# A change to a kernel

A Trainium2 kernel in Tile for eight cores. Each change is traced through the code before it is run; then its result is given, and at the end why.

## The inputs

From the reference program:

~~~python
D_MODEL = 1024
BATCH = 1
SEQ = 128
DEPTH = 2
DEC_BATCH = 1
DEC_SEQ = 256
PAST_LEN = 128
GRID_W = 64
HEAD_DIM = 64
N_Q_HEADS = 8
N_KV_HEADS = 2
Q_PER_KV = N_Q_HEADS // N_KV_HEADS
Q_W = N_Q_HEADS * HEAD_DIM
KV_W = N_KV_HEADS * HEAD_DIM
CONV_CH = D_MODEL // 2
CONV_K = 31
CONV_PAD = CONV_K // 2
MIX_WIDTH = Q_W + CONV_CH
IN_COLS = Q_W + 2 * KV_W + 2 * CONV_CH
AXIS_PAIRS = HEAD_DIM // 4
ROPE_THETA = 10000.0
Q_BLOCK = 128
N_EXPERTS = 16
N_GROUPS = 4
EXPERTS_PER_GROUP = N_EXPERTS // N_GROUPS
TOP_K = 2
D_FF_EXPERT = 512
EPS = 1e-6
kernel_name = 'hybrid_diffusion_attn_conformer_moe_step'
_drawn_inputs = setup_float32
def setup_float32(seed: int = 0) -> dict:
    key = jax.random.key(0)
    ks = jax.random.split(key, 24)
    f32 = jnp.float32
    nrm = lambda k, shape, s: jax.random.normal(k, shape, f32) * s
    return {
        'x_prompt': nrm(ks[0], (BATCH, SEQ, D_MODEL), 1.0),
        'x_sample': nrm(ks[1], (DEC_BATCH, DEC_SEQ, D_MODEL), 1.0),
        'cache_k': nrm(ks[2], (DEC_BATCH, DEPTH, PAST_LEN, N_KV_HEADS, HEAD_DIM), 1.0),
        'cache_v': nrm(ks[3], (DEC_BATCH, DEPTH, PAST_LEN, N_KV_HEADS, HEAD_DIM), 1.0),
        'c': nrm(ks[4], (DEC_BATCH, D_MODEL), 1.0),
        'c_ctx': nrm(ks[5], (D_MODEL,), 1.0),
        'w_mod': nrm(ks[6], (DEPTH, D_MODEL, 6 * D_MODEL), 0.5 * D_MODEL ** -0.5),
        'b_mod': nrm(ks[7], (DEPTH, 6 * D_MODEL), 0.02),
        'norm1_g': 1.0 + nrm(ks[8], (DEPTH, D_MODEL), 0.02),
        'norm2_g': 1.0 + nrm(ks[9], (DEPTH, D_MODEL), 0.02),
        'w_in': nrm(ks[10], (DEPTH, D_MODEL, IN_COLS), D_MODEL ** -0.5),
        'q_norm_g': 1.0 + nrm(ks[11], (DEPTH, HEAD_DIM), 0.02),
        'k_norm_g': 1.0 + nrm(ks[12], (DEPTH, HEAD_DIM), 0.02),
        'conv_dw_w': nrm(ks[13], (DEPTH, CONV_K, CONV_CH), CONV_K ** -0.5),
        'conv_dw_b': nrm(ks[14], (DEPTH, CONV_CH), 0.02),
        'conv_ln_g': 1.0 + nrm(ks[15], (DEPTH, CONV_CH), 0.02),
        'conv_ln_b': nrm(ks[16], (DEPTH, CONV_CH), 0.02),
        'w_out': nrm(ks[17], (DEPTH, MIX_WIDTH, D_MODEL), MIX_WIDTH ** -0.5),
        'w_router': nrm(ks[18], (D_MODEL, N_EXPERTS), D_MODEL ** -0.5),
        'b_router': nrm(ks[19], (N_EXPERTS,), 0.01),
        'w_gate': nrm(ks[20], (DEPTH, N_EXPERTS, D_MODEL, D_FF_EXPERT), D_MODEL ** -0.5),
        'w_up': nrm(ks[21], (DEPTH, N_EXPERTS, D_MODEL, D_FF_EXPERT), D_MODEL ** -0.5),
        'w_down': nrm(ks[22], (DEPTH, N_EXPERTS, D_FF_EXPERT, D_MODEL), D_FF_EXPERT ** -0.5),
    }
def setup_float32(seed=0):
    import zlib
    import numpy as np
    out = dict(_drawn_inputs(seed))
    spreads = {}
    factors = {'norm1_g': 2.955,
     'q_norm_g': 8.0,
     'k_norm_g': 3.035,
     'conv_dw_b': 3.196,
     'conv_ln_g': 6.242,
     'conv_ln_b': 5.532,
     'cache_k': 8.0,
     'cache_v': 8.0}
    for name, (base, spread) in spreads.items():
        noise = np.random.default_rng([zlib.crc32(name.encode()), seed]).standard_normal(out[name].shape)
        drawn = base * np.exp(spread * noise) if base else spread * noise
        out[name] = __import__('jax').numpy.asarray(drawn.astype(out[name].dtype))
    for name, factor in factors.items():
        out[name] = (out[name] * factor).astype(out[name].dtype)
    return out
def setup_inputs():
    return {k: jnp.asarray(v).astype(jnp.bfloat16) for k, v in setup_float32(0).items()}
~~~

## The kernel

This version passes the check below. Parts that the changes do not touch are left out, as marked.

~~~python
import numpy as np
import concourse.bass as bass
from concourse import mybir
ALL = ("core_a", "core_b", "hbm")
F32 = mybir.dt.float32
BF = mybir.dt.bfloat16
FP = mybir.dt.float16
ALU = mybir.AluOpType
ACT = mybir.ActivationFunctionType
AX = mybir.AxisListType
GROUPS = [list(range(8))]
EPS = 1e-6
SYNC = mybir.DependencyInfo(mybir.DependencyClass.Sync, mybir.DependencyReason.DATA)
def input_shard_spec():
    return {
# ... lines 16 to 19 left out
        "w_mod": (None, ALL, None),
        "cache_k": (None, None, None, "core_a", None),
        "cache_v": (None, None, None, "core_a", None),
        "conv_dw_w": (None, None, ALL),
        "conv_dw_b": (None, ALL),
        "w_gate": (None, ALL, None, None),
        "w_up": (None, ALL, None, None),
        "w_down": (None, ALL, None, None),
    }
def _rope_tables():
# ... lines 30 to 33 left out
    c = np.stack([cos, cos], axis=2).reshape(256, 64).T
    s = np.stack([-sin, sin], axis=2).reshape(256, 64).T
# ... lines 36 to 47 left out
class Stream:
    pass
def kernel(tc, ins, outs):
    nc = tc.nc
    V, S, P, T = nc.vector, nc.scalar, nc.gpsimd, nc.tensor
    rope_dram = nc.inline_tensor(_rope_tables(), name="rope_tab")
    identb_dram = nc.inline_tensor(np.eye(128).astype(mybir.dt.np(BF)), name="identb_tab")
    mats_dram = nc.inline_tensor(np.stack([_perm(), _blockones()], axis=1).astype(mybir.dt.np(BF)), name="mats_tab")
    ORDER = {mybir.EngineType.PE, mybir.EngineType.Activation, mybir.EngineType.DVE, mybir.EngineType.SP}
    with (
        tc.sbuf_pool(name="const", bufs=1) as cp,
        tc.sbuf_pool(name="wts", bufs=1) as wp,
        tc.sbuf_pool(name="w2", bufs=2) as wp2,
        tc.sbuf_pool(name="act", bufs=1) as ap,
        tc.sbuf_pool(name="act2", bufs=2) as ap2,
        tc.psum_pool(name="psS", bufs=5) as ppS,
        tc.psum_pool(name="psP", bufs=3) as ppP,
        tc.manual_schedule(engines=ORDER),
# ... lines 66 to 71 stand in the diff
            for prev, c in reversed(chain):
                left -= c
                if left < 0:
                    if throttle:
# ... lines 76 to 87 stand in the diff
        load_wmod(0, ((0, 1), (1, 2)))
        vm_in = cp.tile([128, 128], BF, name="vm_in")
        S.dma_start(out=vm_in[0:96, :], in_=ins["b_mod"][:, :].rearrange("l (q p) -> (l q) p", p=128))
        S.dma_start(out=vm_in[96:112, :], in_=ins["norm1_g"][:, :].rearrange("l (k p) -> (l k) p", p=128))
        S.dma_start(out=vm_in[112:128, :], in_=ins["norm2_g"][:, :].rearrange("l (k p) -> (l k) p", p=128))
        identb = cp.tile([128, 128], BF, name="identb")
        nc.sync.dma_start(out=identb[:], in_=identb_dram[:, :])
        xin = cp.tile([48, 1024], BF, name="xin")
        nc.sync.dma_start(out=xin[0:32, :], in_=ins["x_sample"][0])
        nc.sync.dma_start(out=xin[32:48, :], in_=ins["x_prompt"][0])
        pid = nc.sync.partition_id()
        own = pid // 4
        oth = 1 - own
        wqkv, wab, wout, wgu, wdn = [None, None], [None, None], [None, None], [None, None], [None, None]
        def load_win(l):
            w = wqkv[l] = wp2.tile([128, 8, 320], BF, name="wqkv", tag="wqkv")
            wi = ins["w_in"][l]
            for dst, src in ((0, pid * 64), (64, 512 + own * 64), (128, 640 + own * 64),
                             (192, 640 + oth * 64), (256, 512 + oth * 64)):
# ... lines 107 to 135 stand in the diff
        rope = cp.tile([128, 2, 256], F32, name="rope")
        cwin = cp.tile([16, 2, 128], BF, name="cwin")
        P.memset(cwin[:], 0.0)
        ck = cp.tile([128, 2, 64], BF, name="ck")
        cv = cp.tile([128, 2, 64], BF, name="cv")
        wr = cp.tile([128, 8, 16], BF, name="wr")
        br_bf = cp.tile([32, 16], BF, name="br_bf")
        load_win(0)
        wload(mats[:], mats_dram[:, :, :], 0.28)
        for h in range(2):
# ... lines 146 to 164 stand in the diff
        P.memset(lnones[:], 1.0 / 512.0)
        epsc = cp.tile([128, 1], F32, name="epsc")
        P.memset(epsc[:], EPS)
        onec = cp.tile([128, 1], F32, name="onec")
        P.memset(onec[:], 1.0)
        def tile(pool, s, shape, dt, name):
            n = name + s.name
            return pool.tile(shape, dt, name=n, tag=n)
        def gather(dst, src, stream):
            with tc.collective(replica_groups=GROUPS, shared_outs=[dst], sems=1, stream=stream) as cc:
                inc = cc.remote_dma_broadcast_einops(dst, src, remote_sem=cc.sems[0], repeat="R p f -> S p R f")
                cc.wait_inc(cc.sems[0], inc, acquire=[dst])
        def alltoall(dst, src, stream, pattern="R p S f -> S p R f"):
            with tc.collective(replica_groups=GROUPS, shared_outs=[dst], sems=1, stream=stream) as cc:
                inc = cc.remote_dma_broadcast_einops(dst, src, remote_sem=cc.sems[0], rearrange=pattern)
                cc.wait_inc(cc.sems[0], inc, acquire=[dst])
        def sigmoid(out, x, tmp):
            S.activation(tmp, x, ACT.Exp, scale=-1.0)
            S.activation(tmp, tmp, ACT.Ln, bias=onec[0:tmp.shape[0]])
            S.activation(out, tmp, ACT.Exp, scale=-1.0)
        ce = cp.tile([128, 2], F32, name="ce")
        S.activation(ce[:], cin[:], ACT.Exp, scale=-1.0)
        V.tensor_scalar(out=ce[:], in0=ce[:], scalar1=1.0, scalar2=None, op0=ALU.add)
        V.reciprocal(out=ce[:], in_=ce[:])
        cT = cp.tile([128, 2], FP, name="cT")
        V.tensor_tensor(out=cT[:], in0=ce[:], in1=cin[:], op=ALU.mult)
        vmps = ppP.tile([128, 128], BF, name="ps", tag="ps")
        T.transpose(vmps[:], vm_in[:], identb[:])
        vm = cp.tile([128, 128], F32, name="vm")
        V.tensor_copy(out=vm[:, 96:128], in_=vmps[:, 96:128])
        V.tensor_scalar(out=vm[:, 0:96], in0=vmps[:, 0:96], scalar1=0.125, scalar2=None, op0=ALU.mult)
# ... lines 196 to 201 stand in the diff
                         start=True, stop=True)
            nm = "%d_%d" % (l, i0)
            ml = cp.tile([128, 8 * n, 2], F32, name="ml" + nm, tag="ml%d" % n)
            b0 = 48 * l + 8 * i0
# ... lines 206 to 212 stand in the diff
                if i0 <= i < i1:
                    t = cp.tile([128, 8, 2], F32, name="%s_%d" % (a, l))
                    V.scalar_tensor_tensor(out=t[:], in0=m[:, i - i0], scalar=1.0,
                                           in1=vm[:, off + 8 * l:off + 8 * l + 8].unsqueeze(2).to_broadcast([128, 8, 2]),
                                           op0=ALU.add, op1=ALU.mult)
                    mods[l][a] = t[:]
            for i, a in ((0, "sh1"), (2, "g1"), (3, "sh2"), (5, "g2")):
                if i0 <= i < i1:
                    mods[l][a] = m[:, i - i0]
        def bck(m, v, nt):
            return m[:, :, v:v + 1].to_broadcast([128, 8, nt])
        sS, sP = Stream(), Stream()
        sS.name, sS.nt, sS.N, sS.v, sS.pp, sS.rows = "S", 32, 256, 0, ppS, slice(0, 32)
# ... lines 226 to 233 stand in the diff
            for k in range(8):
                T.transpose(xps[:, k, :], xin[s.rows, 128 * k:128 * k + 128], identb[s.rows, s.rows])
            V.tensor_copy(out=s.x[:], in_=xps[:])
            s.z = []
            for l in range(2):
                z = cp.tile([128, s.N + 32], FP, name="z%s%d" % (s.name, l))
                P.memset(z[:], 0.0)
                s.z.append(z)
        def norm_mod(s, a, sh, out):
# ... lines 243 to 249 stand in the diff
            xa = tile(ap, s, [128, 8, nt], F32, "xa")
            V.tensor_tensor(out=xa[:], in0=s.x[:], in1=bck(a(), s.v, nt), op=ALU.mult)
            r = tile(ap, s, [128, nt], F32, "rn")
            S.activation(r[:], sps[:], ACT.Ln, bias=epsc[:])
            S.activation(r[:], r[:], ACT.Exp, scale=-0.5)
            V.tensor_tensor(out=xa[:], in0=xa[:], in1=r[:].unsqueeze(1).to_broadcast([128, 8, nt]), op=ALU.mult)
            V.tensor_tensor(out=out, in0=xa[:], in1=bck(sh(), s.v, nt), op=ALU.add)
        def norm1(s, l):
            h = tile(ap, s, [128, 8, s.nt], FP, "h")
# ... lines 259 to 283 stand in the diff
        V.tensor_copy(out=ident_t[:], in_=identb[:])
        ident = ident_t[:]
        gsel = cp.tile([2, 2, 128], BF, name="gsel")
        for e in range(2):
            V.tensor_copy(out=gsel[:, e, :], in_=identb[0:2, e:e + 1].to_broadcast([2, 128]))
# ... lines 289 to 334 stand in the diff
                T.matmul(q[:], lhsT=wqkv[l][:, k, c0:c1], rhs=s.hall[:, :, k, :], start=k == 0, stop=k == 7)
            return q
        def head_sumsq(s, sq, rows):
            sp_ = ps(s, [128, s.N])
            T.matmul(sp_[0:rows], lhsT=blk[0:rows, 0:rows], rhs=sq[0:rows], start=True, stop=True)
            return sp_
        def head_rsqrt(s, sp_, rows):
            r = tile(ap, s, [128, s.N], F32, "hr")
            S.activation(r[0:rows], sp_[0:rows], ACT.Ln, bias=epsc[0:rows])
            S.activation(r[0:rows], r[0:rows], ACT.Exp, scale=-0.5)
            return r
        def attention(s, l):
# ... lines 347 to 352 stand in the diff
            if isS:
                V.tensor_copy(out=kT[:, 0:128], in_=kTc[:, l, :])
            qk = proj(s, l, 0, 128)
            sq = tile(ap, s, [128, N], BF, "hsq")
            S.square(sq[:], qk[:])
            X = tile(ap, s, [128, N], FP, "X")
# ... lines 359 to 365 stand in the diff
                T.matmul(rot[:], lhsT=permh[:], rhs=X[:], start=True, stop=True)
            r = head_rsqrt(s, sp_, 128)
            vT = tile(ap, s, [nv, N], FP, "vT")
            S.copy(out=vT[:], in_=vp[:])
            abp = ps(s, [128, 8, nt])
            for k in range(8):
                T.matmul(abp[:], lhsT=wab[l][:, k, :], rhs=s.hall[:, :, k, :], start=k == 0, stop=k == 7)
            if isS:
                t1 = tile(ap, s, [128, N], F32, "t1")
                V.tensor_tensor(out=t1[:], in0=X[:], in1=Ct[:, l], op=ALU.mult)
                t2 = tile(ap, s, [128, N], F32, "t2")
                V.tensor_tensor(out=t2[:], in0=rot[:], in1=St[:, l], op=ALU.mult)
                V.tensor_tensor(out=t1[:], in0=t1[:], in1=t2[:], op=ALU.add)
                V.tensor_tensor(out=qT[:], in0=t1[0:64], in1=r[0:64], op=ALU.mult)
                V.tensor_tensor(out=kT[:, 128:384], in0=t1[hi], in1=r[hi], op=ALU.mult)
            else:
# ... lines 382 to 388 stand in the diff
                    T.transpose(vtp[:, t, :], vT[:, 128 * t:128 * t + 128], identh[0:64, 0:64])
                elif t == 0:
                    T.transpose(vtp[:].rearrange("p t d -> p (t d)"), vT[:], identh[:])
            sc = []
            for i in range(nq):
                sc.append(ps(s, [128, 128 * nk]))
                T.matmul(sc[i][:], lhsT=qT[:, 128 * i:128 * i + 128], rhs=kT[:], start=True, stop=True)
            mx = [tile(ap, s, [128, 1], F32, "mx%d" % i) for i in range(nq)]
            for i in range(nq):
                V.tensor_reduce(out=mx[i][:], in_=sc[i][:], axis=AX.X, op=ALU.max, negate=True)
            v = s.v_sb = tile(ap, s, [128, 2, 64], FP, "v")
            eb = tile(ap, s, [64, N], F32, "eb")
            sigmoid(eb[:], abp[hi].rearrange("p r t -> p (r t)"), eb[:])
            pe = [tile(ap, s, [128, 128 * nk], FP, "pe%d" % i) for i in range(nq)]
            sm = [tile(ap, s, [128, 1], F32, "sm%d" % i) for i in range(nq)]
            for i in range(nq):
                S.activation(pe[i][:], sc[i][:], ACT.Exp, bias=mx[i][:], accum_out=sm[i][:])
            S.copy(out=v[:], in_=vtp[:])
            for rr in range(2):
                V.tensor_tensor(out=s.z[l][64 * rr:64 * rr + 64, 15 - rr:15 - rr + N], in0=eb[:],
                                in1=abp[0:64].rearrange("p r t -> p (r t)"), op=ALU.mult)
# ... lines 410 to 416 stand in the diff
                T.matmul(cps[hi], lhsT=cdiag[:, l, j, :], rhs=s.z[l][:, 2 * j:2 * j + N], start=j == 0, stop=j == 15)
            S.activation(mix[hi].rearrange("p r t -> p (r t)"), cps[hi], ACT.Identity, bias=vt[hi, 46 + l:47 + l])
            pT = tile(ap, s, [128, nk, N], FP, "pT")
            for i in range(nq):
                pps = ps(s, [128, nk, 128], FP)
# ... lines 422 to 428 stand in the diff
                T.matmul(o[:], lhsT=vv, rhs=pT[:, t, :], start=t == 0, stop=t == nk - 1)
# ... lines 430 to 436 stand in the diff
            for j in range(8):
                T.matmul(lps[hi, 0, :], lhsT=lnones[hi], rhs=mixr[hi, j, :], start=j == 0, stop=j == 7)
            mean = tile(ap, s, [128, nt], F32, "mean")
            V.tensor_copy(out=mean[hi], in_=lps[hi, 0, :])
# ... lines 441 to 447 stand in the diff
            S.square(m2[hi], lps[hi, 0, :])
            V.tensor_tensor(out=m2[hi], in0=lps[hi, 1, :], in1=m2[hi], op=ALU.subtract)
            V.tensor_scalar(out=m2[hi], in0=m2[hi], scalar1=0.0, scalar2=None, op0=ALU.max)
            rl = tile(ap, s, [128, nt], F32, "rl")
            S.activation(rl[hi], m2[hi], ACT.Ln, bias=epsc[hi])
            S.activation(rl[hi], rl[hi], ACT.Exp, scale=-0.5)
            V.tensor_tensor(out=zn[hi], in0=zn[hi], in1=vt[hi, 48 + 8 * l:56 + 8 * l].unsqueeze(2).to_broadcast(shp), op=ALU.mult)
            mo = tile(ap, s, [128, 8, nt], FP, "mo")
            V.tensor_copy(out=mo[0:64], in_=mixr[0:64])
            V.tensor_tensor(out=zn[hi], in0=zn[hi], in1=rl[hi].unsqueeze(1).to_broadcast(shp), op=ALU.mult)
            V.tensor_tensor(out=zn[hi], in0=zn[hi], in1=vt[hi, 64 + 8 * l:72 + 8 * l].unsqueeze(2).to_broadcast(shp), op=ALU.add)
# ... lines 459 to 479 stand in the diff
            ko = proj(s, l, 256, 320)
            sq = tile(ap, s, [64, N], BF, "hsqo")
# ... lines 482 to 494 stand in the diff
            kv = tile(ap, s, [128, 2, 2, 64], BF, "kv")
            V.tensor_copy(out=kv[:, 0], in_=kps[:])
# ... lines 497 to 505 stand in the diff
            def t(shape, name):
                return tile(ap, s, shape, F32, name)
            sg = t([nt, 16], "sg")
            S.activation(sg[:], rps[:], ACT.Exp, scale=-1.0)
            V.tensor_scalar(out=sg[:], in0=sg[:], scalar1=1.0, scalar2=None, op0=ALU.add)
            V.reciprocal(out=sg[:], in_=sg[:])
            sb = t([nt, 16], "sb")
            V.tensor_tensor(out=sb[:], in0=sg[:], in1=br[0:nt], op=ALU.add)
            s4 = sb[:].rearrange("p (g e) -> p g e", e=4)
            pr = t([nt, 4, 6], "pr")
            V.tensor_tensor(out=pr[:, :, 0:3], in0=s4[:, :, 0:3], in1=s4[:, :, 1:4], op=ALU.add)
            V.tensor_tensor(out=pr[:, :, 3:5], in0=s4[:, :, 0:2], in1=s4[:, :, 2:4], op=ALU.add)
            V.tensor_tensor(out=pr[:, :, 5:6], in0=s4[:, :, 0:1], in1=s4[:, :, 3:4], op=ALU.add)
            gs = t([nt, 4], "gs")
            V.tensor_reduce(out=gs[:], in_=pr[:], axis=AX.X, op=ALU.max)
            gm = t([nt, 1], "gm")
            V.tensor_reduce(out=gm[:], in_=gs[:], axis=AX.X, op=ALU.max)
            off = t([nt, 4], "off")
            V.tensor_scalar(out=off[:], in0=gs[:], scalar1=gm[:], scalar2=-1.0e30, op0=ALU.is_lt, op1=ALU.mult)
            mk = t([nt, 16], "mk")
            V.tensor_tensor(out=mk[:].rearrange("p (g e) -> p g e", e=4), in0=s4,
                            in1=off[:].unsqueeze(2).to_broadcast([nt, 4, 4]), op=ALU.add)
            t8 = t([nt, 8], "t8")
            V.max(out=t8[:], in_=mk[:])
            gw = t([nt, 16], "gw")
            gsum = t([nt, 1], "gsum")
            V.scalar_tensor_tensor(out=gw[:], in0=mk[:], scalar=t8[:, 1:2], in1=sg[:], op0=ALU.is_ge, op1=ALU.mult,
                                   accum_out=gsum[:])
# ... lines 534 to 553 stand in the diff
            pend = None
            def post(c, gu):
                eg = tile(ap2, s, [128, N], F32, "eg")
                sigmoid(eg[:], gu[:, 0, :], eg[:])
                V.tensor_tensor(out=eg[:], in0=eg[:], in1=gu[:, 0, :], op=ALU.mult)
                V.tensor_tensor(out=hid[:, c, :], in0=eg[:], in1=gu[:, 1, :], op=ALU.mult)
            def gate(e):
                V.tensor_tensor(out=hid[:, 4 * e:4 * e + 4, :], in0=hid[:, 4 * e:4 * e + 4, :],
# ... lines 562 to 567 stand in the diff
                for j in range(2):
                    for k in range(8):
# ... lines 570 to 582 stand in the diff
                dp = ps(s, [128, 8, nt])
                for ef in range(8):
                    T.matmul(dp[:], lhsT=wdn[l][ef // 4][:, ef % 4, 128 * d:128 * d + 128], rhs=hid[:, ef, :],
                             start=ef == 0, stop=ef == 7)
                i, kk = d // 4, d % 4
# ... lines 588 to 606 stand in the diff
                for k in range(4):
                    T.transpose(yp[:, k, :], s.x[:, 4 * i + k, :], ident)
# ... lines 609 to 633 stand in the diff
~~~

## The check

Each version is built for the chip and then run in the instruction-level simulator with its race detector on. The run must end, and the outputs must be finite and agree with the reference within bounds. A version can fail by a data race, a semaphore race, a deadlock, NaN or inf, wrong values, a read of memory that it has not written, or a refusal by the build. The simulator fills memory that was never written with NaN and refuses most reads of bytes that still belong to an earlier tile. Tile gives a tile its slot at its first write; tiles of one tag take their slots in the order in which the code first writes them, while other ready work may be reordered; a deadlock over slots is found when the kernel is built. The race detector takes semaphore waits and drains, with what follows from them, as order. Queue order serves between TensorE's matmuls and transposes, except in the row-tile case below; on another engine it does not order a compute instruction's write after an earlier compute instruction's read, whatever the distance. It also counts as data races, when nothing orders them, two engines on one PSUM bank and 32-partition quadrant, reads included; two matmuls from different row tiles of one tiling mode into one bank and quadrant; and two Pool instructions in which different Q7 cores both read or both write the same 16 partitions, the cores being counted from each operand's start partition. A wait on an engine's compute instruction covers its earlier compute instructions. Most reads of SBUF or PSUM bytes last written under another tensor's name are refused, padding included.

## Change 1, to the kernel above

~~~diff
--- before.py
+++ after.py
@@ -66,6 +66,7 @@
     ):
         S.preload_act_table_set("natural_log_exp_and_others")
         chain = []
+        clock = [0.0, 1.5]
         def wload(out, in_, cost=1.57, throttle=True):
             d = nc.sync.dma_start(out=out, in_=in_)
             left = 3.2 - cost
@@ -76,12 +77,15 @@
                         tc.add_manual_dep(d.ins, prev.ins.name, SYNC, reason="bounded queue")
                     break
             chain.append((d, cost))
+            clock[1] = max(clock[1], clock[0]) + cost
+            return clock[1] + 2.2
         wmod = [None, None]
+        arrive = {}
         def load_wmod(l, pieces):
             if wmod[l] is None:
                 wmod[l] = wp.tile([128, 6144], BF, name="wmod%d" % l, tag="wmod")
             for i0, i1 in pieces:
-                wload(wmod[l][:, 1024 * i0:1024 * i1], ins["w_mod"][l, :, 1024 * i0:1024 * i1], 0.78 * (i1 - i0))
+                arrive["wmod", l] = wload(wmod[l][:, 1024 * i0:1024 * i1], ins["w_mod"][l, :, 1024 * i0:1024 * i1], 0.78 * (i1 - i0))
         cin = cp.tile([128, 2], BF, name="cin")
         S.dma_start(out=cin[:, 0:1], in_=ins["c"][:, :].rearrange("o p -> p o"))
         S.dma_start(out=cin[:, 1:2], in_=ins["c_ctx"][:].rearrange("(p o) -> p o", o=1))
@@ -107,29 +111,35 @@
                 wload(w[:, :, dst:dst + 64], wi[:, bass.ds(src, 64)].rearrange("(k p) c -> p k c", p=128), 0.73)
             w = wab[l] = wp2.tile([128, 8, 128], BF, name="wab", tag="wab")
             for half in range(2):
-                wload(w[:, :, 64 * half:64 * half + 64],
+                arrive["win", l] = wload(w[:, :, 64 * half:64 * half + 64],
                       wi[:, bass.ds(768 + 512 * half + pid * 64, 64)].rearrange("(k p) c -> p k c", p=128), 0.73)
         def load_wout(l):
             w = wout[l] = wp.tile([128, 8, 1024], BF, name="wout", tag="wout")
             for q in range(2):
                 for h in range(2):
-                    wload(w[64 * h:64 * h + 64, 4 * q:4 * q + 4, :],
+                    arrive["wout", l] = wload(w[64 * h:64 * h + 64, 4 * q:4 * q + 4, :],
                           ins["w_out"][l, 512 * h + 256 * q:512 * h + 256 * q + 256].rearrange("(s p) d -> p s d", p=64))
+        def load_gu(l, e):
+            if e == 0:
+                wgu[l], wdn[l] = [], []
+            w = wp.tile([128, 8, 2, 512], BF, name="wgu%d" % e, tag="wgu%d" % e)
+            for q in range(2):
+                for j, n in enumerate(("w_gate", "w_up")):
+                    arrive["gu", l, e] = wload(w[:, 4 * q:4 * q + 4, j, :],
+                                               ins[n][l, e, 512 * q:512 * q + 512].rearrange("(k p) f -> p k f", p=128))
+            wgu[l].append(w)
+        def load_dn(l, e):
+            w = wp.tile([128, 4, 1024], BF, name="wdn%d" % e, tag="wdn%d" % e)
+            for q in range(2):
+                arrive["dn", l, e] = wload(w[:, 2 * q:2 * q + 2, :],
+                                           ins["w_down"][l, e, 256 * q:256 * q + 256].rearrange("(f p) d -> p f d", p=128))
+            wdn[l].append(w)
         def load_experts(l):
-            wgu[l], wdn[l] = [], []
-            for e in range(2):
-                w = wp.tile([128, 8, 2, 512], BF, name="wgu%d" % e, tag="wgu%d" % e)
-                for q in range(2):
-                    for j, n in enumerate(("w_gate", "w_up")):
-                        wload(w[:, 4 * q:4 * q + 4, j, :],
-                              ins[n][l, e, 512 * q:512 * q + 512].rearrange("(k p) f -> p k f", p=128))
-                wgu[l].append(w)
-            for e in range(2):
-                w = wp.tile([128, 4, 1024], BF, name="wdn%d" % e, tag="wdn%d" % e)
-                for q in range(2):
-                    wload(w[:, 2 * q:2 * q + 2, :],
-                          ins["w_down"][l, e, 256 * q:256 * q + 256].rearrange("(f p) d -> p f d", p=128))
-                wdn[l].append(w)
+            for f in (load_gu, load_dn):
+                for e in range(2):
+                    f(l, e)
+        def arrived(*key):
+            return lambda: key in arrive and arrive[key] <= clock[0]
         mats = cp.tile([128, 2, 128], BF, name="mats")
         vt_in = cp.tile([80, 128], BF, name="vt_in")
         P.memset(vt_in[:], 0.0)
@@ -146,19 +156,15 @@
             wload(vt_in[44:46, 64 * h:64 * h + 64], (ins["q_norm_g"], ins["k_norm_g"])[h][:, :], 0.1)
         wload(vt_in[46:48, 64:128], ins["conv_dw_b"][:, :], 0.1)
         wload(vt_in[48:64, 64:128], ins["conv_ln_g"][:, :].rearrange("l (s p) -> (l s) p", p=64), 0.1)
-        wload(vt_in[64:80, 64:128], ins["conv_ln_b"][:, :].rearrange("l (s p) -> (l s) p", p=64), 0.1)
+        arrive["small",] = wload(vt_in[64:80, 64:128], ins["conv_ln_b"][:, :].rearrange("l (s p) -> (l s) p", p=64), 0.1)
         wload(rope[:], rope_dram[:, :, :], 0.76)
         for l in range(2):
             flat = ins["conv_dw_w"][l].flatten()
             wload(cwin[0:15, l, :], flat[0:1920].rearrange("(j c) -> j c", c=128), 0.1)
             wload(cwin[15:16, l, 0:64], flat[1920:1984].rearrange("(j c) -> j c", c=64), 0.1)
         wload(ck[:], ins["cache_k"][0, :, :, 0, :].rearrange("l t d -> t l d"), 0.2)
-        wload(cv[:], ins["cache_v"][0, :, :, 0, :].rearrange("l t d -> t l d"), 0.2)
-        load_wmod(0, ((2, 4), (4, 6)))
-        wload(wr[:], ins["w_router"][:, :].rearrange("(k p) e -> p k e", p=128), 0.45)
-        wload(br_bf[:], ins["b_router"][:].rearrange("(o e) -> o e", o=1).to_broadcast([32, 16]), 0.1)
-        load_wout(0)
-        load_experts(0)
+        arrive["small2",] = wload(cv[:], ins["cache_v"][0, :, :, 0, :].rearrange("l t d -> t l d"), 0.2)
+        ready = {}
         ones_bf = cp.tile([128, 128], BF, name="ones_bf")
         P.memset(ones_bf[:], 1.0 / 1024.0)
         lnones = cp.tile([128, 64], BF, name="lnones")
@@ -196,6 +202,7 @@
         mods = [dict(), dict()]
         def modulation(l, i0, i1):
             n = i1 - i0
+            yield 0, arrived("wmod", l)
             mps = ppS.tile([128, 8 * n, 2], F32, name="ps", tag="ps")
             for q in range(8 * n):
                 T.matmul(mps[:, q, :], lhsT=wmod[l][:, 1024 * i0 + 128 * q:1024 * i0 + 128 * q + 128], rhs=cT[:],
@@ -206,7 +213,8 @@
             V.tensor_tensor(out=ml[:], in0=mps[:], in1=vm[:, b0:b0 + 8 * n].unsqueeze(2).to_broadcast([128, 8 * n, 2]), op=ALU.add)
             mall = ap.tile([128, 8, 16 * n], F32, name="mall" + nm, tag="mall")
             gather(mall[:], ml[:].rearrange("p q v -> p (q v)"), "M")
-            yield 5.0
+            mods[l]["sent%d" % i0] = True
+            yield 0.2 * n, 3.5 + 0.2 * n
             m = cp.tile([128, n, 8, 2], F32, name="m" + nm)
             V.tensor_reduce(out=m[:].rearrange("p i k v -> p (i k v)"), in_=mall[:].rearrange("p r f -> p f r"), axis=AX.X, op=ALU.add)
             for i, a, off in ((1, "a1", 96), (4, "a2", 112)):
@@ -226,8 +234,6 @@
         sP.name, sP.nt, sP.N, sP.v, sP.pp, sP.rows = "P", 16, 128, 1, ppP, slice(32, 48)
         def ps(s, shape, dt=F32):
             return s.pp.tile(shape, dt, name="ps", tag="ps")
-        mod_a = modulation(0, 0, 2)
-        next(mod_a)
         for s in (sS, sP):
             s.x = cp.tile([128, 8, s.nt], F32, name="x" + s.name)
             xps = ps(s, [128, 8, s.nt], BF)
@@ -243,7 +249,7 @@
             nt = s.nt
             sq = tile(ap, s, [128, 8, nt], BF, "sq")
             S.square(sq[:], s.x[:])
-            yield 0.7
+            yield 0, 0.6
             sps = ps(s, [128, nt])
             for k in range(8):
                 T.matmul(sps[:], lhsT=ones_bf[:], rhs=sq[:, k, :], start=k == 0, stop=k == 7)
@@ -259,25 +265,28 @@
             yield from norm_mod(s, lambda: mods[l]["a1"], lambda: mods[l]["sh1"], h[:])
             s.hall = tile(ap, s, [128, 8, 8, s.nt], FP, "hall")
             gather(s.hall[:].rearrange("p r k t -> p r (k t)"), h[:].rearrange("p k t -> p (k t)"), s.name)
-            yield 4.5
-        def interleave(chain_, bulk):
-            live = True
-            for w in chain_:
-                while live and w > 0:
-                    t = next(bulk, None)
-                    live = t is not None
-                    w -= t if live else 0
-            if live:
-                for _ in bulk:
-                    pass
-        def run(*gens):
-            for g in gens:
-                for _ in g:
-                    pass
-        def lockstep(*gens):
-            gens = list(gens)
-            while gens:
-                gens = [g for g in gens if next(g, None) is not None]
+            clock[1] = max(clock[1], clock[0]) + s.nt / 22
+            yield 0.2, 4.2 + s.nt / 22
+        procs = []
+        def spawn(prio, gen):
+            procs.append([0.0, prio, len(procs), gen])
+        def drive():
+            while procs:
+                best = None
+                for p in procs:
+                    ok = p[0]() if callable(p[0]) else p[0] <= clock[0]
+                    if ok and (best is None or p[1] < best[1]):
+                        best = p
+                if best is None:
+                    later = [p[0] for p in procs if not callable(p[0])] + [a for a in arrive.values() if a > clock[0]]
+                    clock[0] = min(t for t in later if t > clock[0])
+                    continue
+                step = next(best[3], None)
+                if step is None:
+                    procs.remove(best)
+                else:
+                    clock[0] += step[0]
+                    best[0] = step[1] if callable(step[1]) else clock[0] + step[1]
         identh = cp.tile([128, 128], FP, name="identh")
         V.tensor_copy(out=identh[:], in_=identb[:])
         ident_t = cp.tile([128, 128], F32, name="ident")
@@ -289,46 +298,54 @@
         idd = cp.tile([128, 64], F32, name="idd")
         V.tensor_copy(out=idd[0:64, :], in_=identb[0:64, 0:64])
         V.tensor_copy(out=idd[64:128, :], in_=identb[64:128, 64:128])
-        run(mod_a)
-        lockstep(norm1(sS, 0), norm1(sP, 0))
         permh = cp.tile([128, 128], FP, name="permh")
-        V.tensor_copy(out=permh[:], in_=mats[:, 0, :])
         blk = mats[:, 1, :]
-        vps = ppP.tile([128, 80], BF, name="ps", tag="ps")
-        T.transpose(vps[:], vt_in[:], identb[0:80, 0:80])
         vt = cp.tile([128, 80], F32, name="vt")
-        V.tensor_copy(out=vt[:], in_=vps[:])
         gq = cp.tile([128, 2], F32, name="gq")
-        V.tensor_scalar(out=gq[0:64], in0=vt[0:64, 44:46], scalar1=0.125, scalar2=None, op0=ALU.mult)
-        V.tensor_copy(out=gq[64:128], in_=vt[64:128, 44:46])
         gqh = cp.tile([128, 2], FP, name="gqh")
-        V.tensor_copy(out=gqh[:], in_=gq[:])
-        gsp = ppP.tile([128, 2], F32, name="ps", tag="ps")
-        T.matmul(gsp[:], lhsT=permh[:], rhs=gqh[:], start=True, stop=True)
         gsw = cp.tile([128, 2], F32, name="gsw")
-        V.tensor_copy(out=gsw[:], in_=gsp[:])
         Ct = cp.tile([128, 2, 256], F32, name="Ct")
         St = cp.tile([128, 2, 256], F32, name="St")
-        cwps = ppP.tile([128, 2, 16], BF, name="ps", tag="ps")
-        for l in range(2):
-            T.transpose(cwps[:, l, :], cwin[:, l, :], identb[0:16, 0:16])
         cwT = cp.tile([128, 2, 16], F32, name="cwT")
-        V.tensor_copy(out=cwT[:], in_=cwps[:])
         cdiag = cp.tile([128, 2, 16, 64], BF, name="cdiag")
         kTc = cp.tile([64, 2, 128], FP, name="kTc")
-        ckp = ppP.tile([64, 2, 128], BF, name="ps", tag="ps")
-        for l in range(2):
-            T.transpose(ckp[:, l, :], ck[:, l, :], identb[:])
-        S.copy(out=kTc[:], in_=ckp[:])
         cvh = cp.tile([128, 2, 64], FP, name="cvh")
-        S.copy(out=cvh[:], in_=cv[:])
         br = cp.tile([32, 16], F32, name="br")
         def tables(l):
             V.tensor_scalar(out=Ct[:, l], in0=rope[:, 0], scalar1=gq[:, l:l + 1], scalar2=None, op0=ALU.mult)
             V.tensor_scalar(out=St[:, l], in0=rope[:, 1], scalar1=gsw[:, l:l + 1], scalar2=None, op0=ALU.mult)
             V.tensor_tensor(out=cdiag[:, l], in0=idd[:].unsqueeze(1).to_broadcast([128, 16, 64]),
                             in1=cwT[:, l, :].unsqueeze(2).to_broadcast([128, 16, 64]), op=ALU.mult)
-        tables(0)
+        def constants():
+            yield 0, arrived("small")
+            V.tensor_copy(out=permh[:], in_=mats[:, 0, :])
+            vps = ppP.tile([128, 80], BF, name="ps", tag="ps")
+            T.transpose(vps[:], vt_in[:], identb[0:80, 0:80])
+            V.tensor_copy(out=vt[:], in_=vps[:])
+            V.tensor_scalar(out=gq[0:64], in0=vt[0:64, 44:46], scalar1=0.125, scalar2=None, op0=ALU.mult)
+            V.tensor_copy(out=gq[64:128], in_=vt[64:128, 44:46])
+            V.tensor_copy(out=gqh[:], in_=gq[:])
+            yield 0.1, 1.0
+            gsp = ppP.tile([128, 2], F32, name="ps", tag="ps")
+            T.matmul(gsp[:], lhsT=permh[:], rhs=gqh[:], start=True, stop=True)
+            V.tensor_copy(out=gsw[:], in_=gsp[:])
+            yield 0, arrived("small2")
+            cwps = ppP.tile([128, 2, 16], BF, name="ps", tag="ps")
+            for l in range(2):
+                T.transpose(cwps[:, l, :], cwin[:, l, :], identb[0:16, 0:16])
+            V.tensor_copy(out=cwT[:], in_=cwps[:])
+            ckp = ppP.tile([64, 2, 128], BF, name="ps", tag="ps")
+            for l in range(2):
+                T.transpose(ckp[:, l, :], ck[:, l, :], identb[:])
+            S.copy(out=kTc[:], in_=ckp[:])
+            S.copy(out=cvh[:], in_=cv[:])
+            tables(0)
+            ready["const"] = True
+            yield 0, arrived("br")
+            V.tensor_copy(out=br[:], in_=br_bf[:])
+            ready["br"] = True
+            yield 0, lambda: ready.get("moe")
+            tables(1)
         def proj(s, l, c0, c1):
             q = ps(s, [c1 - c0, s.N])
             for k in range(8):
@@ -347,6 +364,8 @@
             N, nt = s.N, s.nt
             hi = slice(64, 128)
             isS = s is sS
+            u = N / 300
+            yield 0, lambda: arrived("win", l)() and ready.get("const")
             nk, nq = (3, 2) if isS else (1, 1)
             kT = tile(ap, s, [64, 128 * nk], FP, "kT")
             qT = tile(ap, s, [64, N], FP, "qT")
@@ -359,7 +378,7 @@
             V.tensor_copy(out=X[:], in_=qk[:])
             nv = 64 if isS else 128
             vp = proj(s, l, 128, 128 + nv)
-            yield 0.8
+            yield 2 * u, 0.7
             sp_ = head_sumsq(s, sq, 128)
             if isS:
                 rot = ps(s, [128, N])
@@ -382,7 +401,7 @@
                 for dst, rows in ((kT, hi), (qT, slice(0, 64))):
                     V.scalar_tensor_tensor(out=dst[:], in0=X[rows], scalar=gq[rows, l:l + 1], in1=r[rows],
                                            op0=ALU.mult, op1=ALU.mult)
-            yield 1.2
+            yield u + 0.2, 1.0
             vtp = ps(s, [128, 2, 64], FP)
             for t in range(2):
                 if isS:
@@ -410,7 +429,7 @@
             for i in range(nq):
                 V.reciprocal(out=sm[i][:], in_=sm[i][:])
                 V.tensor_scalar(out=pe[i][:], in0=pe[i][:], scalar1=sm[i][:], scalar2=None, op0=ALU.mult)
-            yield 2.2
+            yield 0.5 * u, 2.2
             mix = tile(ap, s, [128, 8, nt], FP, "mix")
             cps = ps(s, [128, N])
             for j in range(16):
@@ -422,7 +441,7 @@
                 for t in range(nk):
                     T.transpose(pps[:, t, :], pe[i][:, 128 * t:128 * t + 128], identh[:])
                 V.tensor_copy(out=pT[:, :, 128 * i:128 * i + 128], in_=pps[:])
-            yield 0.8
+            yield 2.4 * u, 0.6
             o = ps(s, [64, N])
             vs = [cvh[:, l, :], v[:, 0, :], v[:, 1, :]] if isS else [v[:, 0, :]]
             for t, vv in enumerate(vs):
@@ -430,7 +449,7 @@
             V.tensor_copy(out=mix[0:64].rearrange("p r t -> p (r t)"), in_=o[:])
             mixr = tile(ap, s, [128, 8, nt], FP, "mixr")
             alltoall(mixr[:], mix[:], s.name)
-            yield 2.6
+            yield 0.3, 3.0
             zsq = tile(ap, s, [128, 8, nt], BF, "zsq")
             S.square(zsq[hi], mixr[hi])
             lps = ps(s, [128, 2, nt])
@@ -441,7 +460,7 @@
             zn = tile(ap, s, [128, 8, nt], F32, "zn")
             shp = [64, 8, nt]
             V.tensor_tensor(out=zn[hi], in0=mixr[hi], in1=mean[hi].unsqueeze(1).to_broadcast(shp), op=ALU.subtract)
-            yield 0.3
+            yield 0.22, 0
             for j in range(8):
                 T.matmul(lps[hi, 1, :], lhsT=lnones[hi], rhs=zsq[hi, j, :], start=j == 0, stop=j == 7)
             m2 = tile(ap, s, [128, nt], F32, "m2")
@@ -459,21 +478,26 @@
             tz = tile(ap, s, [128, 8, nt], F32, "tz")
             sigmoid(tz[hi], zn[hi], tz[hi])
             V.tensor_tensor(out=mo[hi], in0=tz[hi], in1=zn[hi], op=ALU.mult)
-            yield 4.0
+            yield 0.22, 4.0
+            yield 0, arrived("wout", l)
             wps = ps(s, [128, 8, nt])
             for k in range(8):
                 for j in range(8):
                     T.matmul(wps[:, k, :], lhsT=wout[l][:, j, 128 * k:128 * k + 128], rhs=mo[:, j, :], start=j == 0, stop=j == 7)
+            s.used_wout[l] = True
             tr = tile(ap, s, [128, 8, nt], F32, "tr")
             V.tensor_tensor(out=tr[:], in0=wps[:], in1=bck(mods[l]["g1"], s.v, nt), op=ALU.mult)
             V.tensor_tensor(out=s.x[:], in0=s.x[:], in1=tr[:], op=ALU.add)
+            yield 1.8, 0.9
+            yield 0, lambda: "a2" in mods[l]
             h2 = s.h2 = tile(ap, s, [128, 8, nt], FP, "h2")
             yield from norm_mod(s, lambda: mods[l]["a2"], lambda: mods[l]["sh2"], h2[:])
             s.hall2 = tile(ap, s, [128, 8, 8, nt], FP, "hall2")
             gather(s.hall2[:].rearrange("p r k t -> p r (k t)"), h2[:].rearrange("p k t -> p (k t)"), s.name)
             s.kT = kT
             s.gbc = None
-            yield 1.5
+            clock[1] = max(clock[1], clock[0]) + nt / 22
+            yield 0.2, 0
         def cache_out(l):
             s, hi = sP, slice(64, 128)
             N = s.N
@@ -482,13 +506,13 @@
             S.square(sq[:], ko[:])
             Xo = tile(ap, s, [64, N], FP, "Xo")
             V.tensor_copy(out=Xo[:], in_=ko[:])
-            yield 0.8
+            yield 0.45, 0.7
             r = head_rsqrt(s, head_sumsq(s, sq, 64), 64)
             kTo = tile(ap, s, [64, N], FP, "kTo")
             gk = tile(ap, s, [64, 1], F32, "gk")
             V.tensor_copy(out=gk[:], in_=gq[hi, l:l + 1])
             V.scalar_tensor_tensor(out=kTo[:], in0=Xo[:], scalar=gk[:], in1=r[0:64], op0=ALU.mult, op1=ALU.mult)
-            yield 1.6
+            yield 0.1, 1.6
             kps = ps(s, [128, 2, 64], FP)
             T.transpose(kps[:, 0, :], s.kT[:], identh[0:64, 0:64])
             T.transpose(kps[:, 1, :], kTo[:], identh[0:64, 0:64])
@@ -497,9 +521,10 @@
             V.tensor_copy(out=kv[:, 1], in_=s.v_sb[:])
             nc.scalar.dma_start(out=outs[2][0, l], in_=kv[:, 0])
             nc.scalar.dma_start(out=outs[3][0, l], in_=kv[:, 1])
-            yield 0.1
+            yield 0.1, 0
         def router(s):
             nt, h2 = s.nt, s.h2
+            yield 0, lambda: ready.get("br")
             rps = ps(s, [nt, 16])
             for k in range(8):
                 T.matmul(rps[:], lhsT=h2[:, k, :], rhs=wr[:, k, :], start=k == 0, stop=k == 7)
@@ -534,20 +559,20 @@
             V.reciprocal(out=gsum[:], in_=gsum[:])
             gates = t([nt, 16], "gates")
             V.tensor_scalar(out=gates[:], in0=gw[:], scalar1=gsum[:], scalar2=None, op0=ALU.mult)
-            yield 4.0
+            yield 0.2, 4.5
             gps = ps(s, [16, nt])
             T.transpose(gps[:], gates[:], ident_t[0:nt, 0:nt])
             gT = tile(ap, s, [16, nt], FP, "gT")
             V.tensor_copy(out=gT[:], in_=gps[:])
             ge = tile(ap, s, [2, 8, nt], FP, "ge")
             alltoall(ge[:], gT[:], s.name, "R (S e) f -> S e R f")
-            yield 2.6
+            yield 0.05, 3.0
             s.gbc = tile(ap, s, [128, 2, s.N], FP, "gbc")
             gp = ps(s, [128, 2, s.N])
             for e in range(2):
                 T.matmul(gp[:, e, :], lhsT=gsel[:, e, :], rhs=ge[:].rearrange("p r t -> p (r t)"), start=True, stop=True)
             S.copy(out=s.gbc[:], in_=gp[:])
-            yield 0.1
+            yield 0.2, 0
         def experts(s, l):
             N, nt = s.N, s.nt
             hid = tile(ap, s, [128, 8, N], BF, "hid")
@@ -562,6 +587,8 @@
                                 in1=s.gbc[:, e, :].unsqueeze(1).to_broadcast([128, 4, N]), op=ALU.mult)
             for c in range(8):
                 e, f = c // 4, c % 4
+                if f == 0:
+                    yield 0, arrived("gu", l, e)
                 if pend is not None:
                     post(*pend)
                 gu = ps(s, [128, 2, N])
@@ -570,13 +597,15 @@
                         T.matmul(gu[:, j, :], lhsT=wgu[l][e][:, k, j, 128 * f:128 * f + 128],
                                  rhs=s.hall2[:, :, k, :], start=k == 0, stop=k == 7)
                 pend = (c, gu)
-                if c == 7:
-                    assert s.gbc is not None
-                    gate(0)
-                yield 16 * N / 2400
+                if f == 3:
+                    s.used_gu[l][e] = True
+                yield 16 * N / 2400, 0
+            yield 0, lambda: s.gbc is not None
+            gate(0)
             post(*pend)
             gate(1)
-            yield 0.8
+            yield 0, 1.0
+            yield 0, arrived("dn", l, 1)
             send = [tile(ap2, s, [128, 8, 4, nt], BF, "send") for i in range(2)]
             recv = s.recv = [tile(ap2, s, [128, 8, 4 * nt], BF, "recv") for i in range(2)]
             for d in range(8):
@@ -588,19 +617,19 @@
                 S.mul(out=send[i][:, :, kk, :], in_=dp[:], mul=mods[l]["g2"][:, d, s.v:s.v + 1])
                 if kk == 3:
                     alltoall(recv[i][:], send[i][:].rearrange("p s k t -> p s (k t)"), s.name)
-                yield 8 * N / 2400
+                yield 8 * N / 2400, 0
+            s.used_dn[l] = True
         def residual(s):
             nt = s.nt
-            yield 2.5
+            yield 0, 3.2
             for i in range(2):
                 fp = ps(s, [128, 4, nt])
                 for r in range(8):
                     T.matmul(fp[:].rearrange("p k t -> p (k t)"), lhsT=identb[:], rhs=s.recv[i][:, r, :], start=r == 0, stop=r == 7)
                 V.tensor_tensor(out=s.x[:, 4 * i:4 * i + 4, :], in0=s.x[:, 4 * i:4 * i + 4, :], in1=fp[:], op=ALU.add)
+            yield 0.4, 0.4
         def result(s, out):
             nt = s.nt
-            yield from residual(s)
-            yield 0.6
             yt = tile(ap, s, [nt, 1024], BF, "yt")
             for i in range(2):
                 yp = ps(s, [nt, 4, 128])
@@ -609,25 +638,54 @@
                 S.copy(out=yt[:, 512 * i:512 * i + 512], in_=yp[:].rearrange("p k d -> p (k d)"))
             yall = wp.tile([nt, 8, 1024], BF, name="yall" + s.name, tag="wout" if s is sS else "wgu0")
             gather(yall[:], yt[:], s.name)
-            yield 2.0
+            yield 0.5, 2.0
             nc.sync.dma_start(out=out.rearrange("(r t) d -> t r d", t=nt), in_=yall[:])
-        def seq(*gens):
-            for g in gens:
-                yield from g
-        def late_tables():
-            tables(1)
-            yield 0.1
-        mod_b = modulation(0, 2, 6)
-        next(mod_b)
-        interleave(attention(sS, 0), mod_b)
-        V.tensor_copy(out=br[:], in_=br_bf[:])
-        load_wmod(1, ((0, 2), (2, 4), (4, 6)))
-        load_win(1)
-        interleave(seq(router(sS), attention(sP, 0), router(sP), cache_out(0), late_tables(), modulation(1, 0, 6)), experts(sS, 0))
-        load_wout(1)
-        interleave(seq(residual(sS), norm1(sS, 1), attention(sS, 1)), experts(sP, 0))
-        load_experts(1)
-        run(residual(sP), norm1(sP, 1))
-        interleave(seq(router(sS), attention(sP, 1), router(sP)), experts(sS, 1))
-        interleave(seq(cache_out(1), result(sS, outs[1][0])), experts(sP, 1))
-        run(result(sP, outs[0][0]))
+        def stream(s, out):
+            p = 0 if s is sS else 1
+            for l in range(2):
+                yield 0, lambda: "a1" in mods[l]
+                yield from norm1(s, l)
+                yield from attention(s, l)
+                spawn(2 + p, router(s))
+                if s is sP:
+                    spawn(5, cache_out(l))
+                done = []
+                spawn(8 + p, moe(s, l, done))
+                yield 0, lambda: done
+                yield from residual(s)
+            yield from result(s, out)
+        def moe(s, l, done):
+            yield 0, 2.5 + s.nt / 22
+            ready["moe"] = True
+            yield from experts(s, l)
+            done.append(True)
+        def loads():
+            load_wmod(0, ((2, 4), (4, 6)))
+            wload(wr[:], ins["w_router"][:, :].rearrange("(k p) e -> p k e", p=128), 0.45)
+            arrive["br",] = wload(br_bf[:], ins["b_router"][:].rearrange("(o e) -> o e", o=1).to_broadcast([32, 16]), 0.1)
+            load_wout(0)
+            load_experts(0)
+            yield 0, lambda: "sent2" in mods[0]
+            load_wmod(1, ((0, 2), (2, 4), (4, 6)))
+            load_win(1)
+            spawn(4, modulation(1, 0, 6))
+            yield 0, lambda: sS.used_wout[0] and sP.used_wout[0]
+            load_wout(1)
+            for e in range(2):
+                yield 0, lambda: sS.used_gu[0][e] and sP.used_gu[0][e]
+                load_gu(1, e)
+            yield 0, lambda: sS.used_dn[0] and sP.used_dn[0]
+            for e in range(2):
+                load_dn(1, e)
+        for s in (sS, sP):
+            s.used_wout, s.used_dn, s.used_gu = [False, False], [False, False], [[False, False], [False, False]]
+        spawn(0, modulation(0, 0, 2))
+        spawn(0, stream(sS, outs[1][0]))
+        spawn(1, stream(sP, outs[0][0]))
+        spawn(-1, constants())
+        spawn(-2, loads())
+        def later():
+            yield 0, lambda: "a1" in mods[0]
+            yield from modulation(0, 2, 6)
+        spawn(2, later())
+        drive()
~~~

### Trace

1. Hunks in order.
 - `clock`, `arrive`, and a return value on `wload`: Python bookkeeping. SP DMAs and `chain` keep their form.
 - `load_gu`/`load_dn` split: tags `wgu0/1`, `wdn0/1`, same shapes.
 - `load_wmod(0, ((2, 4), (4, 6)))`, `wr`, `br_bf`, `wout`, experts move into `loads()`.
 - `modulation`: a wait, then a `sent` flag (tags `ps` in ppS, `mall`).
 - `interleave`/`run`/`lockstep` become `procs`/`spawn`/`drive`.
 - Constant preparation becomes `constants()` (ppP).
 - `attention`, `router`, `cache_out`, `experts`, `residual`, `result`: yields become pairs, with added conditions.
 - The schedule becomes `stream`, `moe`, `loads`, `later`.
 The kernel's only new data path is the order of emission.

2. Driver. `step[0]` and `step[1]` need every yield to be a pair. The printed yields in `norm_mod`, `norm1`, `attention`, `cache_out`, `router`, `experts`, `residual` and `result` are all pairs. `procs.remove(best)` compares lists: an equal float and priority can occur, but the generator differs by identity, so the right entry goes. Spawning happens inside `next`, after the scan. The lambdas over `l`, `e` and `done` are evaluated only while their generator stands at that value.

3. Can `min(...)` get an empty sequence? That needs every process waiting on a flag. `loads` waits on "sent2", which `later` sets after "a1" of layer 0. `used_wout[0]`, `used_gu[0][e]` and `used_dn[0]` are set by layer 0 work, whose weights are all queued by the end of the first step of `loads`. Layer 1 of S waits on "a1" of `mods[1]`, spawned right after sent2. `experts(sS, 1)` waits on `gu`,1, which needs only P's layer 0. The flag graph runs forward only.

4. First trips. Priority -2 runs `loads` first, so `arrive["wmod", 0]` is overwritten by the later pieces, and `modulation(0, 0, 2)` starts late in the model, at A. That costs time only. `wr` and `br_bf` are therefore written in code before any reader; `br` is written after `arrived("br")` and `router` waits on `ready.get("br")`. `permh`, `vt`, `gq`, `Ct`, `cdiag`, `kTc`, `cvh` all precede `ready["const"]`, which attention awaits. `tables(1)` follows `ready["moe"]` at priority -1, long before layer 1 attention.

5. Is `mods[l]["g1"]` set when attention reads it? The wait on "a2" comes after that read. Layer 0: "a1" at about A+4.3, then `modulation(0, 2, 6)` costs 0.8 and waits 4.3, ending near A+9.4. S finishes norm1's 0.6+0.2+5.65 near A+10.8, and the `wout` step is some 15 later. For layer 1 one call with i0=0, i1=6 sets all six, and norm1 waits on "a1". No KeyError.

6. `mall` has one slot. `modulation(1, 0, 6)` is spawned at sent2, before the reduce of the earlier `mall`. It waits for wmod 1: at least 6×0.78+2.2=6.9 after, against 0.8+4.3=5.1 for the reduce, which also has the better priority (2 against 4). So the reduce comes first in DVE order. The new `wmod` load follows the last matmuls on wmod 0 in code, since sent2 is set after them.

7. PSUM slots, ppP with 3. Attention P: `vp` over a yield, then `sp_`, `abp`: three, with `vp` and `sp_` read at once; then `abp`, `vtp`, `sc[0]`: three. `router`, `cache_out` and `experts` of P overlap: `pend` holds one `gu`, and the others hold none across a yield, so each sees at least two free. `post(*pend)` is emitted before the next `gu`. Attention P of layer 1 begins only after `done`. The `constants` tiles are read in the same step, before attention P. ppS with 5: attention holds `vp` or `abp` or `lps` over yields, at most four within a step (`vp`, `sp_`, `rot`, `abp`; `abp`, `vtp`, two `sc`), with `mps` of modulation read in its own step. No cycle.

8. SBUF slots with one buffer. `cache_out(0)` reads `s.hall`, `s.kT`, `s.v_sb` late. Its waits are 0.7+1.6 at priority 5, while P's moe is at 9 and layer 1 attention needs `done`; the old tiles are read before their successors are written. Its `hr` lies within one step.

9. Experts. Formerly an assert and `gate(0)` sat at c=7; now `gate(0)` follows the wait on `s.gbc`. Slices 0..3 of `hid` are posted at c=1..4, then c=7 is posted and `gate(1)` covers 4..7. `s.gbc = None` is reset at attention's end before `moe` is spawned, so layer 1 cannot take the stale gate. `wdn[l]` holds two tiles when `arrived("dn", l, 1)` is true.

10. SP queue. `load_wout(1)`, `load_gu(1, e)` and `load_dn(1, e)` are emitted after both streams' last matmuls on the old tiles, so every slot wait points backward.

11. `yallS` takes tag "wout". Could S reach `result` before P emits its layer 1 `wout` matmuls? From P's layer 0 end T0: P needs 4.0+5.7+15.0, about 24.7 plus waits for S chunks. S needs its layer 1 attention, its gu work, then 6.8 and 4.0, plus P's costs. S's is the longer, so a flip is unlikely, but suppose one. In that case the gather waits for `wout[1]` to be released; P's matmuls depend on nothing from `yallS`; on SP only output DMAs remain; Pool is not in `ORDER`, so its other ready collectives may go ahead. The Trainium skill does not say how these collectives queue. `yallP` on "wgu0" comes after S's experts.

12. Weighing. Numerics are unchanged; Tile orders conflicting accesses in the order of emission. The riskiest access is `yallS` on the "wout" slot, closed by P's matmuls not depending on it and by Pool lying outside `ORDER`; next is `mall`, closed by the 6.9 against 5.1 arithmetic. The forecast is a pass, with a slot deadlock as the residual danger.

Verdict before the run: it passes the check (chance of passing: 77 in 100).

### Result

The version passed the check.

## Why change 1 passed

A near version read memory that it had not written, or went out of bounds:

~~~text
concourse.bass_interp.WorkerFailure: Worker process crashed during simulation: 1 (exit code 1), 2 (exit code 1), 3 (exit code 1), 4 (exit code 1), 5 (exit code 1), 6 (exit code 1), 7 (exit code 1), 8 (exit code 1)
Worker 1 raised RuntimeError: Attempt to read data for sbuf tensor br_237 (id: 49) accessed memory that's uninitialized
(The other workers' errors are in this exception's `raised`, and on stderr.)
~~~

From that version to this one:

~~~diff
--- before.py
+++ after.py
@@ -342,6 +342,8 @@
             tables(0)
             ready["const"] = True
+            yield 0, arrived("br")
+            V.tensor_copy(out=br[:], in_=br_bf[:])
+            ready["br"] = True
             yield 0, lambda: ready.get("moe")
-            V.tensor_copy(out=br[:], in_=br_bf[:])
             tables(1)
         def proj(s, l, c0, c1):
@@ -523,4 +525,5 @@
         def router(s):
             nt, h2 = s.nt, s.h2
+            yield 0, lambda: ready.get("br")
             rps = ps(s, [nt, 16])
             for k in range(8):
@@ -660,5 +663,5 @@
             load_wmod(0, ((2, 4), (4, 6)))
             wload(wr[:], ins["w_router"][:, :].rearrange("(k p) e -> p k e", p=128), 0.45)
-            wload(br_bf[:], ins["b_router"][:].rearrange("(o e) -> o e", o=1).to_broadcast([32, 16]), 0.1)
+            arrive["br",] = wload(br_bf[:], ins["b_router"][:].rearrange("(o e) -> o e", o=1).to_broadcast([32, 16]), 0.1)
             load_wout(0)
             load_experts(0)
~~~

The easiest place to break was `br`. The router's first step emits `V.tensor_tensor(out=sb[:], in0=sg[:], in1=br[0:nt], op=ALU.add)`, and a dependency on the write of `br` exists only if that write was emitted earlier.

In the near version `V.tensor_copy(out=br[:], in_=br_bf[:])` stood behind `yield 0, lambda: ready.get("moe")`. `router(s)` is spawned at attention's end with no wait, while `moe` yields `2.5 + s.nt / 22` first, 3.95 in the model for S. So the router's add was emitted before the copy. The message, a read of uninitialized `br_237`, fits: the add is the printed reader of `br` (the message does not name the instruction).

Here `constants()` emits the copy after `arrived("br")` and then sets `ready["br"]`. The router opens with `yield 0, lambda: ready.get("br")`, so the write comes first in code and Tile orders the add after it. The stored `arrive["br",]` makes that condition satisfiable, and only after the DMA into `br_bf` is emitted. The deciding rule comes from the code and the message: a flag in the driver fixes emission order, and Tile tracks only what has been emitted.

On a chip. No chip run of this version is shown, and a pass in the simulator leaves that open.

The trace in hindsight. The forecast was right. Step 4 decided it: it named the copy of `br` after `arrived("br")` and the router's wait on `ready.get("br")`, which is exactly what the near version lacked. Step 12 ranked `yallS` and `mall` as riskiest instead.

Step 5, "the `wout` step is some 15 later": S's attention yields add to about 17.5 with u = 256/300; 15.0 is P's sum, rightly used in step 11. The margin over A+9.4 only grows.

The pass settles step 11's doubt for this build: no slot deadlock arose, whichever order the driver chose. Which order it chose is not shown. Step 11's collective queueing rested on what the Trainium skill leaves unsaid.

To carry over. When straight-line emission becomes a driver of generators, check for each constant written inside a generator that its write is emitted before its reader, as by a flag that the reader waits on and that is set after the write is emitted, and that such a flag does not depend on anything the reader itself must do first.
